# A change to a kernel

A Trainium2 kernel in raw Bass. Each change is traced through the code before it is run; then its result is given, and at the end why.

## The inputs

From the reference program:

~~~python
D_MODEL = 1024
BATCH = 1
SEQ = 512
DEPTH = 1
ROPE_THETA = 500000.0
NORM_EPS = 1e-6
BLOCK_Q = 128
MLA_HEADS = 8
MLA_NOPE_DIM = 64
MLA_ROPE_DIM = 32
MLA_QK_DIM = MLA_NOPE_DIM + MLA_ROPE_DIM
MLA_V_DIM = 64
MLA_Q_RANK = 384
MLA_KV_RANK = 256
MLA_WIDTH = MLA_HEADS * MLA_V_DIM
DIFF_HEADS = 4
DIFF_HEAD_DIM = 64
DIFF_V_DIM = 2 * DIFF_HEAD_DIM
DIFF_ROT_DIM = DIFF_HEAD_DIM // 4
DIFF_QK_WIDTH = DIFF_HEADS * 2 * DIFF_HEAD_DIM
DIFF_WIDTH = DIFF_HEADS * DIFF_V_DIM
N_BRANCHES = 2
IN_SIZES = (MLA_Q_RANK, MLA_KV_RANK, MLA_ROPE_DIM, DIFF_QK_WIDTH, DIFF_QK_WIDTH, DIFF_WIDTH, N_BRANCHES * D_MODEL)
IN_WIDTH = MLA_Q_RANK + MLA_KV_RANK + MLA_ROPE_DIM + 2 * DIFF_QK_WIDTH + DIFF_WIDTH + N_BRANCHES * D_MODEL
FFN_HIDDEN = ((-(-8 * D_MODEL // 3) + 255) // 256) * 256
CHUNK = 64
EPS = 1e-6
ATT_HEADS = 16
ATT_KV_HEADS = 2
HEAD_DIM = 64
ATT_GROUP = ATT_HEADS // ATT_KV_HEADS
ATT_WIDTH = ATT_HEADS * HEAD_DIM
KV_WIDTH = ATT_KV_HEADS * HEAD_DIM
def setup_inputs(seed=0):
    out = dict(first_inputs(seed))
    for name, value in second_inputs(seed + 1).items():
        if name != "x":
            out[name + "_2"] = value
    return out
def setup_inputs(seed=0):
    import zlib
    import numpy as np
    out = dict(_drawn_inputs(seed))
    spreads = {}
    factors = {'norm_mix_g': 3.063,
     'b_gate': 3.195,
     'mla_q_norm_g': 8.0,
     'mla_kv_norm_g': 8.0,
     'diff_lambda_k1': 8.0,
     'diff_lambda_q2': 8.0,
     'diff_subln_g': 6.647,
     'norm_ffn_g': 3.972,
     'norm_final_g': 2.842,
     'norm_g_2': 3.021,
     'b_merge_2': 24.562,
     'att_sinks_2': 64.0,
     'sg_b_2': 2.905,
     'sg_ln_g_2': 8.0,
     'sg_ln_b_2': 29.666}
    for name, (base, spread) in spreads.items():
        noise = np.random.default_rng([zlib.crc32(name.encode()), seed]).standard_normal(out[name].shape)
        drawn = base * np.exp(spread * noise) if base else spread * noise
        out[name] = __import__('jax').numpy.asarray(drawn.astype(out[name].dtype))
    for name, factor in factors.items():
        out[name] = (out[name] * factor).astype(out[name].dtype)
    return out
~~~

## The kernel

This version passes the check below. Parts that the changes do not touch are left out, as marked.

~~~python
import math
from contextlib import ExitStack
import concourse.bass as bass
from concourse import mybir
ALU = mybir.AluOpType
ACT = mybir.ActivationFunctionType
AX = mybir.AxisListType
F32 = mybir.dt.float32
F32R = mybir.dt.float32r
I32 = mybir.dt.int32
P = 128
S = 512
TT = S // P
D = 1024
KD = D // P
UNIT = 2048
EPS = 1e-6
NEG = -1e30
MH, MN, MR, MV = 8, 64, 32, 64
MQ = MN + MR
QR, KVR = 384, 256
LAT = QR + KVR + MR
DH, DD, DV = 4, 64, 128
FF = 2816
KF = FF // P
LAMBDA_INIT = 0.8 - 0.6 * math.exp(0.0)
AH, AG, AD = 16, 2, 64
CHUNK = 64
ROWS = [("norm_mix_g", 8), ("b_gate", 16), ("mla_q_norm_g", 3), ("mla_kv_norm_g", 2), ("diff_subln_g", 1),
        ("norm_ffn_g", 8), ("norm_g_2", 8), ("b_merge_2", 16)]
ROW0 = {}
for _n, _c in ROWS:
    ROW0[_n] = sum(c for _, c in ROWS[:len(ROW0)])
NROWS = sum(c for _, c in ROWS)
# ... lines 35 to 68 left out
LAG = 3
class Stream:
# ... lines 71 to 85 left out
    def pieces(self, p):
        a, b = self.cuts[p], self.cuts[p + 1]
        return [(self.first + i, max(a, n0) - n0, min(b, n0 + n) - n0)
# ... lines 89 to 94 stand in the diff
WIN_PIECES = 32
WIN_STEPS = WIN_PIECES + LAG + 2
# ... lines 97 to 108 left out
def build(nc, A):
    with ExitStack() as ctx:
        def sem(name):
            return ctx.enter_context(nc.semaphore(name))
        def sems(names):
            return [sem(n) for n in names.split()]
        def keep(name, shape, dt=F32):
            return ctx.enter_context(nc.sbuf_tensor(name, shape, dt))
        def overlay(*tensors):
            with ExitStack() as sub:
                return [sub.enter_context(nc.sbuf_tensor(n, s, d)) for n, s, d in tensors]
        stage = keep("stage", [P, 2, UNIT])
        w_hi = keep("w_hi", [P, 2, UNIT], F32R)
        w_lo = keep("w_lo", [P, 2, UNIT], F32R)
        (act_hi,) = overlay(("act_hi", [P, KD, S], F32R))
        act_y = keep("act_y", [P, TT, D])
        act_lo = keep("act_lo", [P, KD, S], F32R)
        ident = keep("ident", [P, P])
# ... lines 127 to 129 left out
        col, hcol = keep("col", [P, 64]), keep("hcol", [P, 64])
# ... lines 131 to 133 left out
        rope2 = keep("rope2", [P, 2, S])
        tmp = keep("tmp", [P, 2, S])
        (rope_m, rope_d, pt, dq) = overlay(("rope_m", [P, 2, S], F32), ("rope_d", [P, 2, S], F32), ("pt", [P, 2, S], F32),
# ... lines 137 to 145 stand in the diff
            ("qd", [P, 2 * DH, S], F32R))
        (kd_hi, kd_lo, gates, _, od) = overlay(
            ("kd_hi", [P, 2 * DH, S], F32R), ("kd_lo", [P, 2 * DH, S], F32R), ("gates", [P, 8, S], F32),
            ("pad_od", [P, 16, S], F32), ("od", [P, DH, 2, S], F32R))
        (gates_b,) = overlay(("gates_b", [P, 8, S], F32))
        (_, lt_hi, lt_lo, _, lat) = overlay(
            ("pad_lt", [P, 28, S], F32), ("lt_hi", [P, 5, S], F32R), ("lt_lo", [P, 5, S], F32R),
            ("pad_lat", [P, 2, S], F32), ("lat", [P, TT, LAT], F32))
# ... lines 154 to 156 left out
        with ExitStack() as b2:
            def b2keep(name, shape, dt=F32):
                return b2.enter_context(nc.sbuf_tensor(name, shape, dt))
            def b2share(*tensors):
                with ExitStack() as sub:
                    return [sub.enter_context(nc.sbuf_tensor(n, s, d)) for n, s, d in tensors]
# ... lines 163 to 176 left out
        ps_mm = ctx.enter_context(nc.psum_tensor("ps_mm", [P, 4, S], F32))
        ps_s = ctx.enter_context(nc.psum_tensor("ps_s", [P, 2, S], F32))
        ps_t = ctx.enter_context(nc.psum_tensor("ps_t", [P, S], F32))
        ps_o = ctx.enter_context(nc.psum_tensor("ps_o", [P, S], F32))
        def side_bank(k):
            return (ps_s[:, 0, :], ps_s[:, 1, :], ps_t[:, :], ps_o[:, :])[k % 4]
# ... lines 183 to 188 left out
        part = cut(32)
        nmax, rsum, rinv = cut(8), cut(8), cut(8)
        lsum, lexp, neglam = cut(2), cut(2), cut(1)
# ... lines 192 to 196 left out
        vsum, mean, nmean = cut(16), cut(4), cut(4)
        halfpi = cut(1)
# ... lines 199 to 204 stand in the diff
        (rows_landed, pos_landed, lam_landed, freq_landed, sink_landed, res_landed, gf_landed, wg_landed,
         sgb_landed, ln_landed, fg_landed, out_written) = sems(
            "rows_landed pos_landed lam_landed freq_landed sink_landed res_landed gf_landed wg_landed "
            "sgb_landed ln_landed fg_landed out_written")
        (ident_made, consts_made, iota_made, cols_turned, cols_made) = sems(
            "ident_made consts_made iota_made cols_turned cols_made")
        dve_chain, act_chain, pool_chain = sems("dve_chain act_chain pool_chain")
        (norm_squared, rstd_made, norm_scaled, norm_scaled_act, norm_turned, norm_hi, norm_lo) = sems(
            "norm_squared rstd_made norm_scaled norm_scaled_act norm_turned norm_hi norm_lo")
        angle_ready, sincos_made, lam_summed, lam_exp = sems("angle_ready sincos_made lam_summed lam_exp")
# ... lines 215 to 218 left out
        d_swapped, d_roped, qd_hi_made, qd_lo_made, kd_hi_made, kd_lo_made = sems(
            "d_swapped d_roped qd_hi_made qd_lo_made kd_hi_made kd_lo_made")
        (s_full, max_made, exp_made, p_ready, t_full, pt_made, pv_done, o_hi_made, o_free) = sems(
            "s_full max_made exp_made p_ready t_full pt_made pv_done o_hi_made o_free")
# ... lines 223 to 251 left out
        def unit_source(u):
            name = [n for n, c in COUNTS if U0[n] <= u < U0[n] + c][0]
            i = u - U0[name]
            w = 256
            c0 = 256 * i
            def wide(m, c, at, ks=(4, 4)):
                k0 = sum(ks[:at])
                return m[:, k0:k0 + ks[at], c:c + 512], ks[at], 512
            if name == "lat":
                return wide(w_in, 0, i) if i < 2 else (w_in[:, :, 512:LAT], 8, LAT - 512)
            if name == "dv":
                return wide(w_in, C_DV, i)
            if name == "vs":
                return wide(w_in2, C2["vs"] + 512 * (i // 2), i % 2)
            if name in ("out", "wo"):
                return wide({"out": wout, "wo": wo2}[name], 512 * (i // 2), i % 2)
            if name == "down":
                return wide(w_down, 512 * (i // 6), i % 6, DOWN_K)
            if name == "gate_m":
                c0 = 256 * (i // 2)
                if i % 2:
                    return wbm[:, :, c0:c0 + w], 4, w
                return w_in[:, :, C_G + c0:C_G + c0 + w], 8, w
            if name == "gate_b":
                return w_in[:, :, C_G + 1024 + c0:C_G + 1024 + c0 + w], 8, w
            if name == "qn":
                return uq[:, :, 4 * i:4 * i + 4, 0:MN], 3, 256
            if name == "qp":
                return uq[:, :, :, MN:MQ], 3, 256
            if name == "kn":
                return ukv[:, :, 4 * i:4 * i + 4, 0:MN], 2, 256
            if name == "mv":
                return ukv[:, :, :, MN:MN + MV], 2, 512
            if name in ("dq", "dk"):
                b = {"dq": C_DQ, "dk": C_DK}[name]
                return w_in[:, :, b + c0:b + c0 + w], 8, w
            if name == "mrg_d":
                return wbd[:, :, c0:c0 + w], 4, w
            if name in ("att", "sgo"):
                m = {"att": wao, "sgo": wso}[name]
                return m[:, :, c0:c0 + w], 8, w
            return w_in2[:, :, C2[name] + c0:C2[name] + c0 + w], 8, w
        def slot(t, s, k, w):
            return t[:, s, 0:k * w].rearrange("p (k n) -> p k n", k=k)
        block = ctx.enter_context(nc.Block())
        @block.sync
        def _(sp):
            def load(u, s, src, k, w):
                dst = slot(stage, s, k, w)
                if len(src.shape) == 4:
                    dst = dst.rearrange("p k (h e) -> p k h e", h=src.shape[2])
                    for kk in range(k):
                        sp.dma_start(dst[:, kk], src[:, kk]).then_inc(w_landed[s], 16)
                else:
                    sp.dma_start(dst, src).then_inc(w_landed[s], 16)
            def straight(u):
                if u >= 2:
# ... lines 309 to 322 stand in the diff
            for u in range(2, U0["out"]):
                straight(u)
            sp.wait_ge(od_made, DH)
            sp.wait_ge(diff_pv_done, 4 * DH)
            for t in range(TT):
                sp.dma_start(res[:, t, :], xv[:, t, :]).then_inc(res_landed, 16)
# ... lines 329 to 369 left out
        def _(pool):
            pool.memset(ident[:, :], 1.0).then_inc(pool_chain, 1)
            pool.wait_ge(pool_chain, 1)
            pool.affine_select(out=ident[:, :], in_=ident[:, :], compare_op=ALU.is_equal, fill=0.0, base=0,
                               pattern=[[-1, P]], channel_multiplier=1).then_inc(ident_made, 1)
            pool.memset(tmp[:, 0, 0:P], 0.0).then_inc(pool_chain, 1)
            pool.memset(tmp[:, 1, :], 0.0).then_inc(pool_chain, 1)
            pool.memset(halfpi, math.pi / 2).then_inc(pool_chain, 1)
            pool.wait_ge(pool_chain, 4)
            pool.affine_select(out=tmp[:, 0, 0:P], in_=tmp[:, 0, 0:P], compare_op=ALU.is_ge, fill=NEG, base=0,
                               pattern=[[-1, P]], channel_multiplier=1).then_inc(consts_made, 1)
            wv = tmp[:, 1, :].rearrange("p (e n) -> p e n", e=2)
            for e in range(2):
                pool.wait_ge(consts_made, 2 * e + 1)
# ... lines 384 to 421 stand in the diff
                linked_after(G.tensor_tensor(rope_d[:, i, :], rope_d[:, i, :], xr_b[:, :], ALU.mult))
            for n in range(2 * DH):
                dst = dk[:, n, :] if n < DH else dq[:, n % 2, :]
# ... lines 425 to 428 left out
                G.tensor_tensor(dst, dst, t, ALU.add).then_inc(d_roped, 1)
            v, y, t = diff_var, diff_rstd, diff_nt
            for hd in range(DH):
# ... lines 432 to 437 left out
                for step in range(3):
# ... lines 439 to 443 left out
                    else:
                        G.tensor_tensor(y, y, t, ALU.mult).then_inc(diff_rstd_made, 1)
                        pool.wait_ge(diff_rstd_made, hd + 1)
# ... lines 447 to 454 stand in the diff
                act.wait_ge(w_landed[s], landed_count(u))
                if u >= 2:
                    act.wait_ge(w_used, u - 1)
                nc.scalar.activation(w_hi[:, s, 0:k * w], stage[:, s, 0:k * w], ACT.Copy).then_inc(w_hi_made, 1)
# ... lines 459 to 478 left out
            def norm_hi_chunk(row, base, k):
                act.wait_ge(norm_turned, base + k + 1)
                nc.scalar.activation(act_hi[:, k, :], side_bank(k), ACT.Copy,
                                     scale=col[:, ROW0[row] + k:ROW0[row] + k + 1]).then_inc(norm_hi, 1)
# ... lines 483 to 485 left out
            def gate_bank(u, m, c):
                g = (gates, gates_b)[c // 8][:, c % 8, :]
                act.wait_ge(bank_free, freed(u, m))
                nc.scalar.activation(g, g, ACT.Tanh, scale=0.5,
                                     bias=hcol[:, ROW0["b_gate"] + c:ROW0["b_gate"] + c + 1]).then_inc(gates_made, 1)
            def diff_bank(u, m):
                n = 2 * (u - U0["dk"]) + m
                if n < DH:
                    nc.scalar.activation(dk[:, n, :], bank(u, m), ACT.Copy).then_inc(bank_free_act, 1)
                else:
                    if n >= DH + 2:
                        act.wait_ge(qd_lo_made, 2 * (n - DH - 1))
                    nc.scalar.activation(dq[:, n % 2, :], bank(u, m), ACT.Copy, scale=DD ** -0.5
                                         ).then_inc(bank_free_act, 1)
            def diff_q_hi(hd):
                act.wait_ge(d_roped, DH + hd + 1)
# ... lines 502 to 514 stand in the diff
                                         ).then_inc(signal, 1)
            def half_scale(m, made, out, src, signal):
                act.wait_ge(rstd_made, made)
                t, n = ((1, D), (3, D // 2))[m]
                nc.scalar.activation(out[:, t, 0:n], src[:, t, 0:n], ACT.Copy, scale=rstd[:, t:t + 1]
                                     ).then_inc(signal, 1)
# ... lines 521 to 547 stand in the diff
                if n:
                    act.wait_ge(lat_squared, n)
                squares(lat[:, t, a:b], tmp[:, 0, 0:b - a], ssq[:, 4 * (n // 4) + t:4 * (n // 4) + t + 1], lat_squared)
            hi(2)
# ... lines 552 to 559 stand in the diff
            hi(4)
            sincos(1, rope_d)
# ... lines 562 to 567 left out
            def spread_q(h):
                if h % 4 == 0:
                    act.wait_ge(qp_roped, h // 4 + 1)
                nc.scalar.activation(qm[MN:MQ, h, :], prob[32 * (h % 4):32 * (h % 4) + 32, 2 + h // 4, :],
                                     ACT.Copy).then_inc(q_spread, 1)
            for u in range(U0["qn"] + 1, U0["dk"] + 1):
                hi(u)
                v = u - 1
                if v < U0["qp"] or U0["kn"] <= v < U0["mv"]:
                    dst, i, scale = (qm, v - U0["qn"], MQ ** -0.5) if v < U0["qp"] else (km, v - U0["kn"], 1.0)
                    for m in range(2):
                        nc.scalar.activation(dst[0:MN, 4 * i + 2 * m + 1, :], bank(v, m)[MN:P, :],
                                             ACT.Copy, scale=scale).then_inc(nope_kept, 1)
# ... lines 581 to 591 stand in the diff
                    act.wait_ge(pv_done, p - LAG)
                    nc.scalar.activation(om_hi[rr, h // 2, :], ps_o[rr, :], ACT.Copy).then_inc(o_hi_made, 1)
                if LAG <= p < NP + LAG:
# ... lines 595 to 599 left out
                    nc.scalar.activation(pt[:, q % 2, 0:n], ps_t[:, 0:n], ACT.Copy).then_inc(pt_made, 1)
                if p < NP:
# ... lines 602 to 607 left out
                    nc.scalar.activation(prob[:, p % 4, 0:n], ps_s[:, p % 2, 0:n], ACT.Exp,
                                         bias=nmax[:, p % 4:p % 4 + 1],
# ... lines 610 to 613 left out
                for u, m in MLA_STREAM.banks.get(p, ()):
                    diff_bank(u, m)
# ... lines 616 to 623 stand in the diff
                if p == MLA_STEPS + 1:
# ... lines 625 to 627 left out
            NP = 4 * DH
            for p in range(DIFF_STEPS + 1):
                hd, r = (p - LAG - 4) // 4, (p - LAG - 4) % 4
                if 0 <= hd < DH and r == 0:
                    act.wait_ge(diff_pv_done, 4 * hd + 4)
# ... lines 633 to 635 left out
                    for t in range(TT):
                        c = 4 * (hd % 2) + t
                        nc.scalar.activation(o_sb[:, t * P:(t + 1) * P], ps_o[:, t * P:(t + 1) * P], ACT.Copy,
                                             scale=diff_rinv[:, c:c + 1]).then_inc(o_copied, 1)
# ... lines 640 to 705 left out
            with act.Fori(0, KF // 2) as j:
# ... lines 707 to 718 left out
                for m in range(2):
                    act.wait_ge(bank_free, j * 2 + freed(uf + 1, m))
                    nc.scalar.activation(h_hi[:, bass.ds(j * 2 + m, 1), :], sl[:, m:m + 1, :], ACT.Copy
                                         ).then_inc(h_hi_made, 1)
# ... lines 723 to 728 stand in the diff
                        if kind == 0:
# ... lines 730 to 739 left out
            for i in range(4):
                for m in range(2):
# ... lines 742 to 745 left out
                    for e in range(2):
                        rr = slice(e * AD, e * AD + AD)
# ... lines 748 to 859 left out
        def _(dve):
            V = nc.vector
            chain = [0]
            def link(ins):
                chain[0] += 1
                ins.then_inc(dve_chain, 1)
                return chain[0]
            def after(n):
                dve.wait_ge(dve_chain, n)
# ... lines 869 to 920 left out
            def norm_lo_chunk(row, base, k):
                dve.wait_ge(norm_hi, base + k + 1)
                V.scalar_tensor_tensor(out=act_lo[:, k, :], in0=side_bank(k),
                                       scalar=col[:, ROW0[row] + k:ROW0[row] + k + 1],
                                       in1=act_hi[:, k, :].bitcast(F32), op0=ALU.mult, op1=ALU.subtract
                                       ).then_inc(norm_lo, 1)
# ... lines 927 to 931 left out
            dve.wait_ge(ident_made, 1)
            link(V.tensor_copy(ident_r[:, :], ident[:, :]))
            dve.wait_ge(consts_made, 5)
# ... lines 935 to 959 stand in the diff
            lt = lamv[:, :, :].rearrange("p (a b) n -> p a b n", b=2)
            after(link(V.tensor_tensor(lt[:, :, 0, :], lt[:, :, 0, :], lt[:, :, 1, :], ALU.mult)))
            V.tensor_reduce(lsum, lt[:, :, 0, :], AX.X, ALU.add).then_inc(lam_summed, 1)
# ... lines 963 to 972 left out
            lo(2)
# ... lines 974 to 979 stand in the diff
            dve.wait_ge(lat_squared, 8)
            after(link(V.tensor_scalar(ssq[:, 0:4], ssq[:, 0:4], KVR / QR, None, ALU.mult)))
# ... lines 982 to 1026 left out
            for u in range(U0["qn"], U0["mv"]):
                if u != U0["kn"]:
                    lo(u + 1)
                for m in range(2):
# ... lines 1031 to 1040 left out
                                        ).then_inc(bank_free, 1)
                    else:
# ... lines 1043 to 1069 stand in the diff
                    dve.wait_ge(s_full, p + 1)
                    if p >= 4:
# ... lines 1072 to 1074 left out
                if p > LAG and (p - LAG - 1) % 4 == 3 and p - LAG - 1 < NP:
                    h = (p - LAG - 1) // 4
                    rr = slice((h % 2) * MV, (h % 2) * MV + MV)
# ... lines 1078 to 1090 left out
                for u, m in MLA_STREAM.banks.get(p, ()):
# ... lines 1092 to 1095 left out
                    V.stream_shuffle(tmp[:, n % 2, :], dk[:, n, :] if n < DH else dq[:, n % 2, :], swap8
                                     ).then_inc(d_swapped, 1)
# ... lines 1098 to 1105 stand in the diff
                if p == MLA_STEPS + 1:
                    lo(U0["gate_m"] + 1)
# ... lines 1108 to 1110 left out
            def gated(u, m, c):
                dve.wait_ge(gates_made, c + 1)
                g = (gates, gates_b)[c // 8][:, c % 8, :]
                V.scalar_tensor_tensor(out=g, in0=g, scalar=1.0, in1=bank(u, m),
# ... lines 1115 to 1120 stand in the diff
                if 0 <= hd < DH and r == 3:
                    dve.wait_ge(od_hi_made, hd + 1)
                    V.scalar_tensor_tensor(out=od[:, hd, 1, :], in0=ps_t[:, :],
# ... lines 1124 to 1201 left out
            with dve.Fori(0, KF // 2) as j:
                lo_at(j * 2 + (uf + 1), (uf + 1) % 2, 8, 256)
                lo_at(j * 2 + (uf + 2), uf % 2, 8, 256)
                for m in range(2):
# ... lines 1206 to 1213 left out
                    V.tensor_tensor(h_lo[:, bass.ds(j * 2 + m, 1), :], sl[:, m:m + 1, :],
                                    h_hi[:, bass.ds(j * 2 + m, 1), :].bitcast(F32), ALU.subtract
                                    ).then_inc(h_lo_made, 1)
            ud = U0["down"]
# ... lines 1218 to 1223 stand in the diff
                    add_residual(t, bank(ud + i - 1, t), 512 * n).then_inc(bank_free, 1)
                    dve.wait_ge(bank_free, freed(ud + i - 1, t))
# ... lines 1226 to 1235 left out
            def q_rests(n):
                for e in range(2):
                    rr, other = slice(e * AD, e * AD + AD), slice((1 - e) * AD, (1 - e) * AD + AD)
# ... lines 1239 to 1418 left out
        def _(pe):
# ... lines 1420 to 1427 left out
            def unit(u, s, bank_slot, due, kind, k, w, acts, a=0, b=None, chunk_waits=None, w_by_chunk=False):
# ... lines 1429 to 1440 left out
                for i, n in enumerate(order):
                    m, r = n // per, n % per
                    kk = (n % (3 * k)) // 3
# ... lines 1444 to 1448 left out
                    wp, ap = PASSES[r % 3]
                    wt = slot((w_hi, w_lo)[wp], s, k, w)
                    if kind == "F":
                        ins = T.matmul(ps_mm[:, 2 * bank_slot + m, :], wt[:, kk, m * P:(m + 1) * P],
                                       acts[ap][:, kk, :], start=(r == 0), stop=(r == per - 1),
                                       skip_group_check=chunk_waits is not None)
# ... lines 1455 to 1459 left out
                                       start=(r2 == 0), stop=(r2 == 3 * k - 1))
                    if i == full_at[1] and b == 2 * per:
# ... lines 1462 to 1468 stand in the diff
                first, last = at == 0, at == of - 1
                if not w_by_chunk:
                    pe.wait_ge(w_lo_made, u + 1)
                order = [(t, kk) for t in range(TT) for kk in range(k)]
                if chunk_waits is not None and first:
                    order = [(t, kk) for kk in range(k) for t in range(TT)]
                    for t in range(TT):
                        bank_due(g + t // 2, t % 2)
                seen = 0
                for t, kk in order:
                    if chunk_waits is not None and kk == seen:
                        pe.wait_ge(chunk_waits[0], chunk_waits[1] + k0 + kk + 1)
                        seen += 1
                    if first and kk == 0 and chunk_waits is None:
                        bank_due(g + t // 2, t % 2)
                    for n, (wp, ap) in enumerate(PASSES):
                        ins = T.matmul(ps_mm[:, (2 * (g % 2) + t) % 4, :], acts[ap][:, k0 + kk, t * P:(t + 1) * P],
                                       slot((w_hi, w_lo)[wp], u % 2, k, w)[:, kk, :],
                                       start=(first and kk == 0 and n == 0), stop=(last and kk == k - 1 and n == 2))
                    if t == TT - 1 and kk == k - 1:
# ... lines 1489 to 1496 stand in the diff
                g = group_of(u)
                unit(u, u % 2, g % 2, lambda m: bank_due(g, m), kind, k, w, acts, a, b,
                     chunk_waits=chunk_waits, w_by_chunk=w_by_chunk)
# ... lines 1500 to 1502 left out
            def keep_warm(n):
                for _ in range(n):
                    T.matmul(ps_o[:, :], ident_r[:, :], window_r[:, :, :].rearrange("p e n -> p (e n)"),
                             start=True, stop=True)
            def turn_chunks(src, n, base):
                for t in range(TT):
                    for done, count in scaled_when(t, n, norm_scaled, norm_scaled_act):
                        pe.wait_ge(done, count)
                    for k in range(4):
                        ins = T.transpose(side_bank(k)[:, t * P:(t + 1) * P], src[:, t, k * P:(k + 1) * P],
                                          ident[:, :])
                        if t == TT - 1:
                            ins.then_inc(norm_turned, 1)
                for k in range(4, KD):
                    pe.wait_ge(norm_lo, base + k - 3)
                    for t in range(TT):
# ... lines 1519 to 1543 stand in the diff
            ins.then_inc(xr_turned, 1)
            straight(2, "T", acts_x)
# ... lines 1546 to 1814 left out
~~~

## The check

Each version is built for the chip and then run in the instruction-level simulator with its race detector on. The run must end, and the outputs must be finite and agree with the reference within bounds. A version can fail by a data race, a semaphore race, a deadlock, NaN or inf, wrong values, a read of memory that it has not written, or a refusal by the build. The simulator fills memory that was never written with NaN and refuses most reads of bytes that still belong to an earlier tile.

## Change 1, to the kernel above

~~~diff
--- before.py
+++ after.py
@@ -89,6 +89,10 @@
                 for i, (n0, n) in enumerate(zip(self.begins, self.per)) if a < b and n0 < b and a < n0 + n]
 MLA_STEPS = 4 * MH + LAG
 MLA_STREAM = Stream(U0["dk"], [48] * 4, [0, 0, 1] + [2] * (MLA_STEPS - 3))
+SPLIT_AT = {12 + i: [(0, i)] for i in range(4)}
+SPLIT_AT.update({18 + i: [(1, i)] for i in range(4)})
+SPLIT_AT.update({25 + i: [(2, i)] for i in range(4)})
+SPLIT_AT[MLA_STEPS] = [(3, i) for i in range(4)]
 DIFF_STEPS = 4 * DH + LAG + 4
 DIFF_STREAM = Stream(U0["gate_m"] + 1, [24, 48, 24, 48, 24, 48, 24, 48],
                      [2] * 4 * DH + [4] * LAG + [5, 5, 5, 0])
@@ -137,9 +141,9 @@
                                            ("dq", [P, 2, S], F32))
         (p2, o_sb, o_sq) = overlay(("p2", [P, 2, S], F32), ("o_sb", [P, S], F32), ("o_sq", [P, S], F32))
         res = keep("res", [P, TT, D])
-        (x_in, rows, lamv, _, pos_i, pos_i2, pos_f, rt) = overlay(
+        (x_in, rows, lamv, _, pos_i, pos_f) = overlay(
             ("x_in", [P, TT, D], F32), ("rows", [P, P], F32), ("lamv", [P, 4, DD], F32), ("pad_pos", [P, 8 * S - 384], F32),
-            ("pos_i", [P, S], I32), ("pos_i2", [P, S], I32), ("pos_f", [P, 2, S], F32), ("rt", [P, 4, S], F32))
+            ("pos_i", [P, S], I32), ("pos_f", [P, S], F32))
         (qm, km, vm, dk, dv, om_hi, om_lo, prob, qd) = overlay(
             ("qm", [P, MH, S], F32), ("km", [P, MH, S], F32), ("vm", [P, TT, MH * MV], F32), ("dk", [P, DH, S], F32),
             ("dv", [P, TT, S], F32), ("om_hi", [P, 4, S], F32R), ("om_lo", [P, 4, S], F32R), ("prob", [P, 4, S], F32),
@@ -199,6 +203,7 @@
         freq = cut(2)
         w_landed = [sem("w_landed0"), sem("w_landed1")]
         first_landed = sems(" ".join(f"first_landed{k}" for k in range(4)))
+        first_row_landed, first_turned, first_hi, first_lo = sems("first_row_landed first_turned first_hi first_lo")
         w_hi_made, w_lo_made, w_used = sems("w_hi_made w_lo_made w_used")
         first_bank_full, bank_free, bank_free_act = sems("first_bank_full bank_free bank_free_act")
         x_landed = [sem(f"x_landed{t}") for t in range(TT)]
@@ -309,14 +314,19 @@
                     sp.wait_ge(w_lo_made, u - 1)
                 load(u, u % 2, *unit_source(u))
             xv = A["x"].rearrange("a (t p) d -> p (a t) d", p=P)
+            src0, k0, w0 = unit_source(0)
+            def first_part(kk):
+                sp.dma_start(slot(stage, 0, k0, w0)[:, kk, :], src0[:, kk, :]).then_inc(first_landed[kk], 16)
             for t in range(TT):
                 sp.dma_start(x_in[:, t, :], xv[:, t, :]).then_inc(x_landed[t], 16)
-            src0, k, w = unit_source(0)
-            for kk in range(k):
-                sp.dma_start(slot(stage, 0, k, w)[:, kk, :], src0[:, kk, :]).then_inc(first_landed[kk], 16)
-            straight(1)
+                if t == 0:
+                    first_part(0)
+            first_part(1)
+            first_part(2)
+            first_part(3)
             sp.dma_start(freq, A["rope_freq"]).then_inc(freq_landed, 16)
             sp.dma_start(pos_i[:, :], A["positions"].broadcast_to([P, S])).then_inc(pos_landed, 16)
+            straight(1)
             for i, name in enumerate(("diff_lambda_q1", "diff_lambda_k1", "diff_lambda_q2", "diff_lambda_k2")):
                 sp.dma_start(lamv[:, i, :], A[name].broadcast_to([P, DD])).then_inc(lam_landed, 16)
             sp.dma_start(sinkb, A["att_sinks_2"].broadcast_to([P, AH])).then_inc(sink_landed, 16)
@@ -384,38 +394,13 @@
                 pool.memset(wv[CHUNK:P, e, 0:CHUNK], NEG).then_inc(consts_made, 1)
                 pool.wait_ge(consts_made, 2 * e + 2)
                 pool.memset(wv[0:CHUNK, e, 2 * P - CHUNK:2 * P], NEG).then_inc(consts_made, 1)
-            pool.iota(pos_i2[:, :], pattern=[[1, S]], base=0, channel_multiplier=0).then_inc(iota_made, 1)
+            pool.iota(rope2[:, 0, :].bitcast(I32), pattern=[[1, S]], base=0, channel_multiplier=0).then_inc(iota_made, 1)
             G = nc.gpsimd
             linked = [4]
             def linked_after(ins):
                 linked[0] += 1
                 ins.then_inc(pool_chain, 1)
                 pool.wait_ge(pool_chain, linked[0])
-            def angles(n, table_row, pos):
-                two_pi = 2.0 * math.pi
-                c1 = 6.28125
-                c2 = math.floor((two_pi - c1) * 2 ** 17) / 2 ** 17
-                c3 = math.floor((two_pi - c1 - c2) * 2 ** 26) / 2 ** 26
-                c4 = two_pi - c1 - c2 - c3
-                magic = 1.5 * 2 ** 23
-                if n >= 1:
-                    pool.wait_ge(sincos_made, n)
-                part, kk, r = rt[:, 0, :], rt[:, 1, :], rt[:, 2, :]
-                linked_after(G.tensor_scalar(r, pos, freq[:, table_row:table_row + 1], None, ALU.mult))
-                linked_after(G.tensor_scalar(kk, r, 1.0 / two_pi, magic, ALU.mult, ALU.add))
-                linked_after(G.tensor_scalar(kk, kk, magic, None, ALU.subtract))
-                for c in (c1, c2, c3, c4):
-                    linked_after(G.tensor_scalar(part, kk, -c, None, ALU.mult))
-                    linked_after(G.tensor_tensor(r, r, part, ALU.add))
-                G.tensor_scalar(r, r, 3.1415925, -3.1415925, ALU.min, ALU.max).then_inc(angle_ready, 1)
-            pool.wait_ge(pos_landed, 16)
-            pool.wait_ge(freq_landed, 16)
-            linked_after(G.tensor_copy(pos_f[:, 0, :], pos_i[:, :]))
-            angles(0, 0, pos_f[:, 0, :])
-            angles(1, 1, pos_f[:, 0, :])
-            pool.wait_ge(iota_made, 1)
-            linked_after(G.tensor_copy(pos_f[:, 1, :], pos_i2[:, :]))
-            angles(2, 1, pos_f[:, 1, :])
             pool.wait_ge(sincos_made, 2)
             pool.wait_ge(xr_spread, 1)
             for i in range(2):
@@ -447,8 +432,8 @@
         @block.scalar
         def _(act):
             for name, n in ROWS:
-                act.dma_start(rows[ROW0[name]:ROW0[name] + n, :],
-                              A[name].rearrange("a (r p) -> (a r) p", p=P)).then_inc(rows_landed, 16)
+                act.dma_start(rows[ROW0[name]:ROW0[name] + n, :], A[name].rearrange("a (r p) -> (a r) p", p=P)
+                              ).then_inc(rows_landed if ROW0[name] else first_row_landed, 16)
             def hi(u):
                 s = u % 2
                 src, k, w = unit_source(u)
@@ -502,13 +487,13 @@
                 for e in range(2):
                     rr = slice(e * DD, e * DD + DD)
                     nc.scalar.activation(qd[rr, 2 * hd + e, :], dq[rr, hd % 2, :], ACT.Copy).then_inc(qd_hi_made, 1)
-            def diff_k_hi(hd):
+            def diff_k_hi(hd, piece):
+                e = piece // 2
+                half = (piece % 2) ^ e
                 act.wait_ge(d_roped, hd + 1)
-                act.wait_ge(s_full, 4 * MH)
-                for e in range(2):
-                    for half in range(2):
-                        nc.scalar.activation(kd_hi[half * DD:half * DD + DD, 2 * hd + e, :], dk[e * DD:e * DD + DD, hd, :],
-                                             ACT.Copy).then_inc(kd_hi_made, 1)
+                act.wait_ge(s_full, 8 * hd + 8)
+                nc.scalar.activation(kd_hi[half * DD:half * DD + DD, 2 * hd + e, :], dk[e * DD:e * DD + DD, hd, :],
+                                     ACT.Copy).then_inc(kd_hi_made, 1)
             def scale_tiles(out, src, c0=0, signal=norm_scaled_act):
                 for t, n in ((1, D), (3, D // 2)):
                     nc.scalar.activation(out[:, t, 0:n], src[:, t, 0:n], ACT.Copy, scale=rstd[:, c0 + t:c0 + t + 1]
@@ -521,27 +506,38 @@
             def part_squares(i, t, kind, src, out, signal):
                 c = 8 * kind + 4 * i + t
                 squares(src[:, t, 512 * i:512 * i + 512], out, part[:, c:c + 1], signal)
+            act.wait_ge(first_landed[0], 16)
+            nc.scalar.activation(w_hi[:, 0, 0:512], stage[:, 0, 0:512], ACT.Copy)
             act.wait_ge(cols_made, 1)
-            for k in range(4):
+            for t in range(TT):
+                if t < TT - 1:
+                    act.wait_ge(first_turned, t + 1)
+                else:
+                    act.wait_ge(norm_turned, 1)
+                nc.scalar.activation(act_hi[:, 0, t * P:(t + 1) * P], ps_mm[:, t, 0:P], ACT.Copy,
+                                     scale=col[:, 0:1]).then_inc(first_hi if t < TT - 1 else norm_hi, 1)
+            for k in range(1, 4):
                 cc = slice(512 * k, 512 * k + 512)
                 act.wait_ge(first_landed[k], 16)
                 ins = nc.scalar.activation(w_hi[:, 0, cc], stage[:, 0, cc], ACT.Copy)
                 if k == 3:
                     ins.then_inc(w_hi_made, 1)
                 norm_hi_chunk("norm_mix_g", 0, k)
+            norm_hi_chunk("norm_mix_g", 0, 4)
             hi(1)
+            for k in range(5, KD):
+                norm_hi_chunk("norm_mix_g", 0, k)
             for t in range(TT):
-                norm_hi_chunk("norm_mix_g", 0, 4 + t)
-                act.wait_ge(x_landed[t], 16)
                 if t:
                     act.wait_ge(norm_squared, t)
                 squares(x_in[:, t, :], tmp[:, :, :].rearrange("p a n -> p (a n)"), ssq[:, 12 + t:13 + t], norm_squared)
             def sincos(n, tab):
                 act.wait_ge(angle_ready, n + 1)
-                nc.scalar.activation(rt[:, 3, :], rt[:, 2, :], ACT.Abs).then_inc(act_chain, 1)
+                nc.scalar.activation(tab[:, 1, :], tab[:, 0, :], ACT.Sin).then_inc(act_chain, 1)
                 act.wait_ge(act_chain, 2 * n + 1)
-                nc.scalar.activation(tab[:, 1, :], rt[:, 2, :], ACT.Sin).then_inc(act_chain, 1)
-                nc.scalar.activation(tab[:, 0, :], rt[:, 3, :], ACT.Sin, scale=-1.0, bias=halfpi
+                nc.scalar.activation(tab[:, 0, :], tab[:, 0, :], ACT.Abs).then_inc(act_chain, 1)
+                act.wait_ge(act_chain, 2 * n + 2)
+                nc.scalar.activation(tab[:, 0, :], tab[:, 0, :], ACT.Sin, scale=-1.0, bias=halfpi
                                      ).then_inc(sincos_made, 1)
             def latent_squares(n, t, a, b):
                 act.wait_ge(norm_squared, TT)
@@ -552,8 +548,8 @@
             for t in range(TT):
                 act.wait_ge(bank_free, freed(1, t))
                 latent_squares(t, t, 0, QR)
+            sincos(0, rope_m)
             hi(3)
-            sincos(0, rope_m)
             for t in range(TT):
                 act.wait_ge(bank_free, freed(2, t // 2))
                 latent_squares(TT + t, t, QR, QR + KVR)
@@ -581,11 +577,10 @@
                 if v == U0["kn"] + 1 or v == U0["mv"]:
                     for h in range(2 * (v - U0["kn"]) - 2, 2 * (v - U0["kn"])):
                         spread_q(h)
-            sincos(2, rope2)
             act.wait_ge(lam_summed, 1)
             nc.scalar.activation(lexp, lsum, ACT.Exp).then_inc(lam_exp, 1)
             NP = 4 * MH
-            for p in range(MLA_STEPS + DH):
+            for p in range(MLA_STEPS + 3):
                 if p > LAG and (p - LAG - 1) % 4 == 3 and p - LAG - 1 < NP:
                     h = (p - LAG - 1) // 4
                     rr = slice((h % 2) * MV, (h % 2) * MV + MV)
@@ -616,8 +611,8 @@
                 for u, m in MLA_STREAM.banks.get(p - 2, ()):
                     if u >= U0["dq"]:
                         diff_q_hi(2 * (u - U0["dq"]) + m)
-                if NP + LAG <= p < NP + LAG + DH:
-                    diff_k_hi(p - NP - LAG)
+                for hd, piece in SPLIT_AT.get(p, ()):
+                    diff_k_hi(hd, piece)
                 for h in range(2):
                     for u in MLA_STREAM.started(p - 1 - h):
                         hi_half(u + 1, h)
@@ -723,6 +718,8 @@
             ud = U0["down"]
             for i in range(1, 13):
                 hi(ud + i)
+                if i == 2:
+                    sincos(2, rope2)
                 for t in range(TT if i % 6 == 0 else 0):
                     n = i // 6 - 1
                     for kind, src in enumerate((res, act_y)):
@@ -935,25 +932,51 @@
             link(V.tensor_copy(causal_r[:, :], tmp[:, 0, 0:P]))
             after(link(V.tensor_copy(window_r[:, :, :], tmp[:, 1, :].rearrange("p (e n) -> p e n", e=2))))
             dve.wait_ge(cols_turned, 1)
-            after(link(V.tensor_copy(col[:, 0:NROWS], ps_mm[:, 3, 0:NROWS])))
-            after(link(V.tensor_scalar(col[:, ROW0["diff_subln_g"]:ROW0["diff_subln_g"] + 1],
-                                       col[:, ROW0["diff_subln_g"]:ROW0["diff_subln_g"] + 1], 1.0 - LAMBDA_INIT, None,
-                                       ALU.mult)))
-            V.tensor_scalar(hcol[:, 0:NROWS], col[:, 0:NROWS], 0.5, None, ALU.mult).then_inc(cols_made, 1)
+            V.tensor_copy(col[:, 0:8], ps_mm[:, 3, 0:8]).then_inc(cols_made, 1)
             def scale_tiles(out, src, c0=0, signal=norm_scaled):
                 for t, n in ((0, 0), (2, 0), (3, D // 2)):
                     V.tensor_scalar(out[:, t, n:D], src[:, t, n:D], rstd[:, c0 + t:c0 + t + 1], None, ALU.mult
                                     ).then_inc(signal, 1)
-            for k in range(4):
+            for t in range(TT):
+                if t < TT - 1:
+                    dve.wait_ge(first_hi, t + 1)
+                else:
+                    dve.wait_ge(norm_hi, 1)
+                if t == 0:
+                    V.tensor_tensor(w_lo[:, 0, 0:512], stage[:, 0, 0:512], w_hi[:, 0, 0:512].bitcast(F32), ALU.subtract)
+                tb = slice(t * P, (t + 1) * P)
+                V.scalar_tensor_tensor(out=act_lo[:, 0, tb], in0=ps_mm[:, t, 0:P], scalar=col[:, 0:1],
+                                       in1=act_hi[:, 0, tb].bitcast(F32), op0=ALU.mult, op1=ALU.subtract
+                                       ).then_inc(first_lo if t < TT - 1 else norm_lo, 1)
+            for k in range(1, 4):
                 dve.wait_ge(norm_hi, k + 1)
                 cc = slice(512 * k, 512 * k + 512)
                 ins = V.tensor_tensor(w_lo[:, 0, cc], stage[:, 0, cc], w_hi[:, 0, cc].bitcast(F32), ALU.subtract)
                 if k == 3:
                     ins.then_inc(w_lo_made, 1)
                 norm_lo_chunk("norm_mix_g", 0, k)
+            norm_lo_chunk("norm_mix_g", 0, 4)
             lo(1)
-            for k in range(4, KD):
+            for k in range(5, KD):
                 norm_lo_chunk("norm_mix_g", 0, k)
+            def angles(tab, table_row, pos):
+                two_pi = 2.0 * math.pi
+                c1 = 6.28125
+                c2 = math.floor((two_pi - c1) * 2 ** 17) / 2 ** 17
+                c3 = math.floor((two_pi - c1 - c2) * 2 ** 26) / 2 ** 26
+                c4 = two_pi - c1 - c2 - c3
+                magic = 1.5 * 2 ** 23
+                r, kk = tab[:, 0, :], tab[:, 1, :]
+                after(link(V.tensor_scalar(r, pos, freq[:, table_row:table_row + 1], None, ALU.mult)))
+                after(link(V.tensor_scalar(kk, r, 1.0 / two_pi, magic, ALU.mult, ALU.add)))
+                after(link(V.tensor_scalar(kk, kk, magic, None, ALU.subtract)))
+                for c in (c1, c2, c3, c4):
+                    after(link(V.scalar_tensor_tensor(out=r, in0=kk, scalar=-c, in1=r, op0=ALU.mult, op1=ALU.add)))
+                V.tensor_scalar(r, r, 3.1415925, -3.1415925, ALU.min, ALU.max).then_inc(angle_ready, 1)
+            dve.wait_ge(pos_landed, 16)
+            dve.wait_ge(freq_landed, 16)
+            after(link(V.tensor_copy(pos_f[:, :], pos_i[:, :])))
+            angles(rope_m, 0, pos_f[:, :])
             dve.wait_ge(norm_squared, TT)
             rsqrt(TT, 1.0 / D, made=1, c0=12)
             dve.wait_ge(lam_landed, 64)
@@ -974,6 +997,12 @@
             keep_latents(1)
             dve.wait_ge(xr_turned, 1)
             V.tensor_copy(xr_b[:, :], ps_o[:, :]).then_inc(xr_spread, 1)
+            after(link(V.tensor_copy(col[:, 8:NROWS], ps_s[:, 0, 8:NROWS])))
+            after(link(V.tensor_scalar(col[:, ROW0["diff_subln_g"]:ROW0["diff_subln_g"] + 1],
+                                       col[:, ROW0["diff_subln_g"]:ROW0["diff_subln_g"] + 1], 1.0 - LAMBDA_INIT, None,
+                                       ALU.mult)))
+            V.tensor_scalar(hcol[:, 0:NROWS], col[:, 0:NROWS], 0.5, None, ALU.mult).then_inc(cols_made, 1)
+            angles(rope_d, 1, pos_f[:, :])
             lo(3)
             keep_latents(2)
             lo(4)
@@ -1043,27 +1072,23 @@
                         i = u - U0["kn"]
                         dve.wait_ge(nope_kept, 4 + 2 * i + m + 1)
                         V.tensor_copy(km[0:MN, 4 * i + 2 * m, :], src[0:MN, :]).then_inc(bank_free, 1)
-            dve.wait_ge(sincos_made, 3)
             for t in range(TT):
                 V.tensor_copy(vm[:, t, :], bank(U0["mv"], t)).then_inc(bank_free, 1)
-            dve.wait_ge(lam_exp, 1)
-            after(link(V.tensor_tensor(neglam, lexp[:, 1:2], lexp[:, 0:1], ALU.subtract)))
-            link(V.tensor_scalar(neglam, neglam, LAMBDA_INIT, None, ALU.subtract))
             def diff_q_lo(hd):
                 for e in range(2):
                     rr, other = slice(e * DD, e * DD + DD), slice((1 - e) * DD, (1 - e) * DD + DD)
                     dve.wait_ge(qd_hi_made, 2 * hd + e + 1)
                     V.tensor_tensor(qd[other, 2 * hd + e, :], dq[rr, hd % 2, :], qd[rr, 2 * hd + e, :].bitcast(F32),
                                     ALU.subtract).then_inc(qd_lo_made, 1)
-            def diff_k_lo(hd):
-                for e in range(2):
-                    rr = slice(e * DD, e * DD + DD)
-                    for half in range(2):
-                        dve.wait_ge(kd_hi_made, 4 * hd + 2 * e + 2)
-                        V.tensor_tensor(kd_lo[half * DD:half * DD + DD, 2 * hd + e, :], dk[rr, hd, :],
-                                        kd_hi[rr, 2 * hd + e, :].bitcast(F32), ALU.subtract).then_inc(kd_lo_made, 1)
+            def diff_k_lo(hd, piece):
+                e = piece // 2
+                half = (piece % 2) ^ e
+                rr = slice(e * DD, e * DD + DD)
+                dve.wait_ge(kd_hi_made, 4 * hd + 2 * e + 1)
+                V.tensor_tensor(kd_lo[half * DD:half * DD + DD, 2 * hd + e, :], dk[rr, hd, :],
+                                kd_hi[rr, 2 * hd + e, :].bitcast(F32), ALU.subtract).then_inc(kd_lo_made, 1)
             NP = 4 * MH
-            for p in range(MLA_STEPS + DH):
+            for p in range(MLA_STEPS + 3):
                 if p < NP:
                     n = P * (p % 4 + 1)
                     b = p % 4
@@ -1098,8 +1123,8 @@
                 for u, m in MLA_STREAM.banks.get(p - 2, ()):
                     if u >= U0["dq"]:
                         diff_q_lo(2 * (u - U0["dq"]) + m)
-                if NP + LAG <= p < NP + LAG + DH:
-                    diff_k_lo(p - NP - LAG)
+                for hd, piece in SPLIT_AT.get(p, ()):
+                    diff_k_lo(hd, piece)
                 for h in range(2):
                     for u in MLA_STREAM.started(p - 3 - h):
                         lo_half(u + 1, h)
@@ -1115,6 +1140,9 @@
                                        op0=ALU.add, op1=ALU.mult).then_inc(bank_free, 1)
             for m in range(2):
                 gate_norm(U0["gate_m"], m, m)
+            dve.wait_ge(lam_exp, 1)
+            after(link(V.tensor_tensor(neglam, lexp[:, 1:2], lexp[:, 0:1], ALU.subtract)))
+            link(V.tensor_scalar(neglam, neglam, LAMBDA_INIT, None, ALU.subtract))
             NP = 4 * DH
             for p in range(DIFF_STEPS + 1):
                 hd, r = (p - LAG - 4) // 4, (p - LAG - 4) % 4
@@ -1218,6 +1246,10 @@
             dve.wait_ge(gf_landed, 16)
             for i in range(1, 13):
                 lo(ud + i)
+                if i == 1:
+                    dve.wait_ge(iota_made, 1)
+                    after(link(V.tensor_copy(rope2[:, 0, :], rope2[:, 0, :].bitcast(I32))))
+                    angles(rope2, 1, rope2[:, 0, :])
                 for t in range(TT if i % 6 == 0 else 0):
                     n = i // 6 - 1
                     cc = slice(512 * n, 512 * n + 512)
@@ -1462,7 +1494,7 @@
                         ins.then_inc(w_used, 1)
                     elif i == full_at[0] and b >= per:
                         ins.then_inc(first_bank_full, 1)
-            def wide_unit(u, acts, chunk_waits=None, w_by_chunk=False, after_chunk=None):
+            def wide_unit(u, acts, chunk_waits=None, w_by_chunk=False):
                 src, k, w = unit_source(u)
                 g, (at, of) = group_of(u), PLACE[u]
                 k0 = sum(unit_source(u - at + i)[1] for i in range(at))
@@ -1489,8 +1521,6 @@
                         ins.then_inc(w_used, 1)
                     elif last and kk == k - 1:
                         ins.then_inc(first_bank_full, 1)
-                    if after_chunk is not None and t == TT - 1:
-                        after_chunk(kk)
             acts_x = (act_hi, act_lo)
             def straight(u, kind, acts, a=0, b=None, chunk_waits=None, w_by_chunk=False):
                 src, k, w = unit_source(u)
@@ -1519,25 +1549,42 @@
                         ins = T.transpose(side_bank(k)[:, t * P:(t + 1) * P], src[:, t, k * P:(k + 1) * P], ident[:, :])
                     ins.then_inc(norm_turned, 1)
             pe.wait_ge(dve_chain, 3)
-            keep_warm(8)
-            pe.wait_ge(ident_made, 1)
-            pe.wait_ge(rows_landed, 16 * len(ROWS))
-            T.transpose(ps_mm[:, 3, 0:NROWS], rows[0:NROWS, :], ident[0:NROWS, 0:NROWS]).then_inc(cols_turned, 1)
+            keep_warm(4)
+            pe.wait_ge(first_row_landed, 16)
+            T.transpose(ps_mm[:, 3, 0:8], rows[0:8, :], ident[0:8, 0:8]).then_inc(cols_turned, 1)
             def turn_x(t, k):
-                return T.transpose(side_bank(k)[:, t * P:(t + 1) * P], x_in[:, t, k * P:(k + 1) * P], ident[:, :])
+                out = side_bank(k)[:, t * P:(t + 1) * P] if k else ps_mm[:, t, 0:P]
+                return T.transpose(out, x_in[:, t, k * P:(k + 1) * P], ident[:, :])
+            def first_products(t, kk):
+                for n, (wp, ap) in enumerate(PASSES):
+                    ins = T.matmul(ps_mm[:, t, :], acts_x[ap][:, kk, t * P:(t + 1) * P],
+                                   slot((w_hi, w_lo)[wp], 0, 4, 512)[:, kk, :], start=(kk == 0 and n == 0), stop=False)
+                return ins
             for t in range(TT):
                 pe.wait_ge(x_landed[t], 16)
+                if t == TT - 1:
+                    pe.wait_ge(cols_made, 1)
                 for k in range(4):
                     ins = turn_x(t, k)
                     if t == TT - 1:
                         ins.then_inc(norm_turned, 1)
-            def turn_later(k):
+                    elif k == 0:
+                        ins.then_inc(first_turned, 1)
+                if t:
+                    pe.wait_ge(first_lo, t)
+                    first_products(t - 1, 0)
+            for kk in range(4):
+                pe.wait_ge(norm_lo, kk + 1)
                 for t in range(TT):
-                    ins = turn_x(t, 4 + k)
+                    ins = turn_x(t, 4 + kk)
                 ins.then_inc(norm_turned, 1)
-            pe.wait_ge(cols_made, 1)
-            wide_unit(0, acts_x, chunk_waits=(norm_lo, 0), w_by_chunk=True, after_chunk=turn_later)
+                for t in range(TT):
+                    if kk or t == TT - 1:
+                        ins = first_products(t, kk)
+            ins.then_inc(w_used, 1)
             wide_unit(1, acts_x, chunk_waits=(norm_lo, 0))
+            pe.wait_ge(rows_landed, 16 * (len(ROWS) - 1))
+            T.transpose(ps_s[:, 0, 0:NROWS], rows[0:NROWS, :], ident[0:NROWS, 0:NROWS])
             pe.wait_ge(rstd_made, 1)
             for t in range(TT):
                 ins = T.transpose(ps_o[:, t * P:(t + 1) * P], rstd[:, 12 + t:13 + t].broadcast_to([P, P]), ident[:, :])
~~~

### Trace

1. The diff, in order.
 - `SPLIT_AT` spreads the 16 diff-K pieces over MLA steps 12-15, 18-21, 25-28 and 35.
 - The overlay drops `pos_i2` and `rt`, and makes `pos_f` one S wide.
 - Four semaphores are new: `first_row_landed`, `first_turned`, `first_hi`, `first_lo`.
 - SP: unit 0's part 0, `freq` and positions move earlier, `straight(1)` later.
 - Pool: iota writes `rope2[:, 0, :]` as I32; `angles` leaves Pool.
 - ACT: row 0 gets its own semaphore, `diff_k_hi` goes by piece, chunk 0 goes by tile from `ps_mm`, `sincos` works in place, `sincos(2)` moves to the down phase, and the MLA loop is one step shorter.
 - DVE: `col` is split in two, chunk 0 goes by tile, `angles` arrives, `diff_k_lo` goes by piece, `neglam` moves, and a `sincos_made` wait goes.
 - PE: `after_chunk` goes, unit 0 is hand-written, and a second row transpose goes into `ps_s[:, 0]`.

2. Overlay addresses. After `res`: `x_in` 0-8S, `rows`+`lamv`+pad 8S-16S, `pos_i` 16S-17S, `pos_f` 17S-18S. `qm` is 0-8S, `km` 8S-16S, `vm` 16S-20S, `dk` 20S-24S; `kd_hi` is 0-8S, `kd_lo` 8S-16S, `gates` 16S-24S. `pos_f` is last read by `angles(rope_d, 1, pos_f[:, :])` on DVE, and DVE later writes `vm` there. Those reads are fenced by `after(link(...))`, so the overlap is closed.

3. Start of PE. `pe.wait_ge(ident_made, 1)` is gone. Does PE read `ident` before it exists? `pe.wait_ge(dve_chain, 3)` covers `link(V.tensor_copy(ident_r...))`, which DVE issues after its own `ident_made` wait. Closed. The 8-row transpose waits `first_row_landed` 16, which is one DMA: `ROW0[name]` is 0 only for `norm_mix_g`. The other seven give `16 * (len(ROWS) - 1)`, matched by the later wait.

4. Chunk 0, t=0: `turn_x(0, 0)` writes `ps_mm[:, 0, 0:P]` and increments `first_turned` to 1. ACT has waited `first_landed[0]` and `cols_made` 1, reads bank 0 and gives `first_hi` 1. DVE waits for that, writes `w_lo` part 0, reads bank 0 and gives `first_lo` 1. PE at t=1 turns bank 1, waits `first_lo` 1, then `first_products(0, 0)` overwrites bank 0 with `start=True`. No reader of bank 0 remains. ACT and DVE are strict FIFO in the Trainium skill's TensorE page, and every handover here is a semaphore on the accessing instruction itself or on a later instruction of the same queue.
 t=3: `pe.wait_ge(cols_made, 1)` comes before `ps_mm[:, 3, 0:P]` is written, after DVE read `ps_mm[:, 3, 0:8]`. `norm_turned` goes to 1 at k=0, 4 at k=3. ACT waits `norm_turned` 1 and gives `norm_hi` 1; DVE gives `norm_lo` 1; PE at `kk=0` waits it and does tile 3 only. All four tiles receive chunk 0 once.

5. `kk` loop: kk=0 writes `side_bank(4)`, which is `ps_s[:, 0]`, not used earlier. kk=1 waits `norm_lo` 2 and overwrites bank `ps_s[:, 1]`, whose chunk 1 was read. kk=3 waits 4. `norm_turned` goes 5, 6, 7, 8. ACT chunk 4 needs 5, which needs only `norm_lo` 1, so there is no cycle. `w_hi_made` and `w_lo_made` still step once at k=3, and `w_used` once. Unit 1 continues with `start` false since `first` is false: the PSUM page says such a matmul adds where the bit is set, and each `first_products(t, 0)` wrote all 512 columns of its bank. Sums are kept.

6. Second row transpose into `ps_s[:, 0, 0:NROWS]` carries no increment. Is DVE's read at `col[:, 8:NROWS]` ordered? DVE waits `xr_turned` 1, raised by a later PE instruction, and the TensorE page says matmuls complete in program order. The earlier contents, chunk 4, were read: `wide_unit(1)` waited `norm_lo` 5 to 8. The first `col` use as a scalar by DVE follows `first_hi`, itself after `cols_made`. Rows 8 upward and `hcol` are written before `lo(3)`; the first `angles(rope_d...)` chain wait follows `hcol`, and ACT waits `angle_ready` 2. Closed.

7. `sincos` counts. The old body incremented `act_chain` at Abs and at the first Sin, two per call; the new one at Sin and Abs, also two. Waits 1,2 / 3,4 / 5,6 match. Sin reads `tab[:, 0]` before Abs overwrites it, with `act.wait_ge(act_chain, 2 * n + 1)` between. The last Sin waits for Abs. The result is cosine in slot 0, sine in slot 1, as before.

8. DVE `angles`: `r` and `kk` are slots 0 and 1 of the table; every step is fenced, and `scalar_tensor_tensor` gives `r - c*kk` as the two old operations did. Does ordering deadlock? `sincos(0)` needs `angle_ready` 1, issued before any wait on unit 2. `sincos(1)` follows `hi(4)`; DVE issues `angles(rope_d)` before `lo(3)`, after `xr_turned`, which PE raises before `straight(2)`. No cycle.

9. `rope2`. Pool's iota lands in slot 0; DVE waits `iota_made` 1 at i=1, converts in place with full overlap (each element to its own address), then runs `angles`. `rope2` is a `keep`, so no overlay claims it. ACT waits `angle_ready` 3 after `hi(ud + 2)`; DVE's `lo(ud + 1)` needs only `hi(ud + 1)`. The removed `dve.wait_ge(sincos_made, 3)`: is a later DVE read ordered? `hi(ud + 3)` follows `sincos(2)` on ACT, and `lo(ud + 3)` needs that hi part, so DVE is past it by i=3. The readers of `rope2` are left out.

10. K split. `kd_hi[:, 2*hd+e]` lies on `qm[:, 2*hd+e]`, `kd_lo` on `km` likewise. `act.wait_ge(s_full, 8 * hd + 8)`: one count per step, four steps a head, so heads up to `2*hd+1` are scored. At hd=0, p=12, 8 are needed and 13 are already seen by the exponent step. At hd=2, p=25, 24 are needed; at hd=3, p=35, 32 are needed. DVE follows through `kd_hi_made`. Halves: piece 0 writes half 0 and piece 2 writes half 1, so `half == e` first; `4 * hd + 2 * e + 1` is exactly that piece, and the lo reads only `kd_hi[rr]`. All 16 increments remain.

11. Could `d_roped` stall it? Of 192 matmuls weighted 65, dk head banks end near steps 6, 10, 14 and 18; the pieces come at 12, 18, 25 and 35, after DVE's shuffle for each. DVE now waits `kd_hi_made` 15 where it waited 16, so the last ACT read of `dk[:, 3]` might meet `gates[:, 7]`. The first gate writes are columns 0 and 1 at 16S-18S; column 7 comes units later, and each unit's lo part waits on later ACT hi parts. Closed.

12. Loop end: `MLA_STEPS + 3` gives p up to 37. Heads end at p=35, and `banks.get(p - 2)` reaches step 35, the stream's last bank step. Nothing is cut. `neglam` is made before the diff loop that uses it, after `lam_exp`.

13. Weighing: no fault found. The riskiest access is the early `kd_hi` write over live `qm`, closed by `act.wait_ge(s_full, 8 * hd + 8)`. Next is `rope2` without its old wait, closed through ACT order and `lo(ud + 3)`. The forecast is a pass, with the remaining doubt in the unprinted readers.

Verdict before the run: it passes the check (chance of passing: 83 in 100).

### Result

The version passed the check. It also gave the right result on a Trainium2 chip.

## Why change 1 passed

A near version failed with a data race:

~~~text
PsumBankConflict: PSUM bank conflict (core 0): Activation READ(ps_s) and the earlier PE WRITE(ps_s) both use PSUM bank 4, partitions 0-31, and nothing orders them: the earlier instruction is PE instruction #10 and engine Activation is only synchronized with PE instructions through #6.
Prior Instruction I-4089 :  PE Matmult wait:S[x_landed1]>=16 out=[dt.float32@ps_s_set+128:[[1024, 128], [1, 128]]] in=[dt.float32@ident_set:[[128, 128], [1, 128]], dt.float32@x_in_set+1024:[[4096, 128], [1, 128]]] start_tensor_calc=True stop_tensor_calc=True is_transpose=True tile_size=(128, 128) tile_position=(0, 0)  update:S[first_turned]++1
[cut]
~~~

From that version to this one:

~~~diff
--- before.py
+++ after.py
@@ -515,5 +515,5 @@
                 else:
                     act.wait_ge(norm_turned, 1)
-                nc.scalar.activation(act_hi[:, 0, t * P:(t + 1) * P], side_bank(0)[:, t * P:(t + 1) * P], ACT.Copy,
+                nc.scalar.activation(act_hi[:, 0, t * P:(t + 1) * P], ps_mm[:, t, 0:P], ACT.Copy,
                                      scale=col[:, 0:1]).then_inc(first_hi if t < TT - 1 else norm_hi, 1)
             for k in range(1, 4):
@@ -946,5 +946,5 @@
                     V.tensor_tensor(w_lo[:, 0, 0:512], stage[:, 0, 0:512], w_hi[:, 0, 0:512].bitcast(F32), ALU.subtract)
                 tb = slice(t * P, (t + 1) * P)
-                V.scalar_tensor_tensor(out=act_lo[:, 0, tb], in0=side_bank(0)[:, tb], scalar=col[:, 0:1],
+                V.scalar_tensor_tensor(out=act_lo[:, 0, tb], in0=ps_mm[:, t, 0:P], scalar=col[:, 0:1],
                                        in1=act_hi[:, 0, tb].bitcast(F32), op0=ALU.mult, op1=ALU.subtract
                                        ).then_inc(first_lo if t < TT - 1 else norm_lo, 1)
@@ -1554,5 +1554,6 @@
             T.transpose(ps_mm[:, 3, 0:8], rows[0:8, :], ident[0:8, 0:8]).then_inc(cols_turned, 1)
             def turn_x(t, k):
-                return T.transpose(side_bank(k)[:, t * P:(t + 1) * P], x_in[:, t, k * P:(k + 1) * P], ident[:, :])
+                out = side_bank(k)[:, t * P:(t + 1) * P] if k else ps_mm[:, t, 0:P]
+                return T.transpose(out, x_in[:, t, k * P:(k + 1) * P], ident[:, :])
             def first_products(t, kk):
                 for n, (wp, ap) in enumerate(PASSES):
@@ -1562,4 +1563,6 @@
             for t in range(TT):
                 pe.wait_ge(x_landed[t], 16)
+                if t == TT - 1:
+                    pe.wait_ge(cols_made, 1)
                 for k in range(4):
                     ins = turn_x(t, k)
~~~

The weakest place is chunk 0, which ACT and DVE now read one tile at a time while PE is still transposing. What keeps it safe is `out = side_bank(k)[:, t * P:(t + 1) * P] if k else ps_mm[:, t, 0:P]`, which gives each tile its own bank. While ACT and DVE read bank t, PE turns tile t+1 into bank t+1. It returns to bank t only after `first_lo` t + 1 (the loop's `pe.wait_ge(first_lo, t)` guards bank t - 1), or, for the last tile's bank 3, after `norm_lo` 1.

The near version put all four tiles into `side_bank(0)`, which is `ps_s[:, 0, :]`, in disjoint columns. `first_turned` 1 released ACT for tile 0, and nothing held back the transpose of tile 1. The message names that write: `ps_s_set+128`, reading `x_in_set+1024`, with `S[first_turned]++1`, in bank 4. Counted from 1, four warm-up matmuls, the row transpose and four tile-0 transposes make it PE #10, while ACT is synchronized through #6, tile 0's chunk 0.

The deciding rule is the Trainium skill's PSUM page: two engines collide per bank and 32-partition quadrant, even on disjoint columns. The message agrees.

Moving to `ps_mm` brings in bank 3, from which DVE copies `col[:, 0:8]`; `pe.wait_ge(cols_made, 1)` at the last tile orders that read.

The trace in hindsight. The forecast was right. Step 4 decided it: it traced PE turning bank 1 while bank 0 is read, the return to bank 0 only behind `first_lo` 1, and bank 3 behind `cols_made`. Step 13 ranked the `kd_hi` write over `qm` as riskiest; the near version broke at step 4's place instead.

Step 9 rested on the left-out body of `lo` and on unprinted readers of `rope2`. Step 11 rested on the left-out `Stream` cuts and gate lines, and step 10's remark on the exponent step on left-out ACT lines. The pass settles these doubts for the simulator's checks, and the chip run gave the right result.

To carry over. When readers of one PSUM bank are released tile by tile instead of after the whole bank is written, check which bank the writer's next tile goes to, since disjoint columns of one bank still collide. If the tiles move to other banks, check each new bank's earlier readers too.
